# A change to a kernel

A Trainium2 kernel in Tile. Each change is traced through the code before it is run; then its result is given, and at the end why.

## The inputs

From the reference program:

~~~python
D_MODEL = 2048
BATCH = 1
SEQ = 512
DEPTH = 1
CTX_LEN = 256
GRID_W = 64
N_HEADS = 8
N_KV_HEADS = 2
HEAD_DIM = 128
GROUP = N_HEADS // N_KV_HEADS
ATTN_WIDTH = N_HEADS * HEAD_DIM
KV_WIDTH = N_KV_HEADS * HEAD_DIM
CONV_WIDTH = D_MODEL - ATTN_WIDTH
CONV_GROUPS = 16
CONV_K = 3
IN_WIDTH = ATTN_WIDTH + 2 * KV_WIDTH + 3 * CONV_WIDTH
D_FF = 5632
ROPE_THETA = 10000.0
ROPE_AXIS_DIM = HEAD_DIM // 2
Q_BLOCK = 128
EPS = 1e-6
N_MOD = 6
kernel_name = "hybrid_gqa_shortconv_convffn_dit"
_drawn_inputs = setup_inputs
def setup_inputs(seed: int = 0) -> dict:
    key = jax.random.key(seed)
    ks = jax.random.split(key, 20)
    f32 = jnp.float32
    nrm = lambda k, s, sc: jax.random.normal(k, s, f32) * sc
    return {
        "x": nrm(ks[0], (BATCH, SEQ, D_MODEL), 1.0),
        "c": nrm(ks[1], (BATCH, D_MODEL), 1.0),
        "ctx": nrm(ks[2], (BATCH, CTX_LEN, D_MODEL), 1.0),
        "c_ctx": nrm(ks[3], (D_MODEL,), 1.0),
        "w_ada": nrm(ks[4], (DEPTH, D_MODEL, N_MOD * D_MODEL), 0.5 * D_MODEL ** -0.5),
        "b_ada": nrm(ks[5], (DEPTH, N_MOD * D_MODEL), 0.01),
        "norm1_w": 1.0 + nrm(ks[6], (DEPTH, D_MODEL), 0.02),
        "w_in": nrm(ks[7], (DEPTH, D_MODEL, IN_WIDTH), D_MODEL ** -0.5),
        "q_norm_w": 1.0 + nrm(ks[8], (DEPTH, HEAD_DIM), 0.02),
        "k_norm_w": 1.0 + nrm(ks[9], (DEPTH, HEAD_DIM), 0.02),
        "conv_w": nrm(ks[10], (DEPTH, CONV_K, CONV_WIDTH), CONV_K ** -0.5),
        "attn_out_norm_w": 1.0 + nrm(ks[11], (DEPTH, ATTN_WIDTH), 0.02),
        "conv_out_norm_w": 1.0 + nrm(ks[12], (DEPTH, CONV_WIDTH), 0.02),
        "w_o": nrm(ks[13], (DEPTH, D_MODEL, D_MODEL), D_MODEL ** -0.5),
        "norm2_w": 1.0 + nrm(ks[14], (DEPTH, D_MODEL), 0.02),
        "w_ffn_up": nrm(ks[15], (DEPTH, D_MODEL, 2 * D_FF), D_MODEL ** -0.5),
        "ffn_conv_w": nrm(ks[16], (DEPTH, CONV_K, 2 * D_FF), CONV_K ** -0.5),
        "w_ffn_down": nrm(ks[17], (DEPTH, D_FF, D_MODEL), D_FF ** -0.5),
        "final_norm_w": 1.0 + nrm(ks[18], (D_MODEL,), 0.02),
    }
def setup_inputs(seed=0):
    import zlib
    import numpy as np
    out = dict(_drawn_inputs(seed))
    spreads = {}
    factors = {'b_ada': 3.565,
     'norm1_w': 7.475,
     'q_norm_w': 8.0,
     'k_norm_w': 8.0,
     'attn_out_norm_w': 8.0,
     'conv_out_norm_w': 8.0,
     'norm2_w': 8.0,
     'final_norm_w': 2.844}
    for name, (base, spread) in spreads.items():
        noise = np.random.default_rng([zlib.crc32(name.encode()), seed]).standard_normal(out[name].shape)
        drawn = base * np.exp(spread * noise) if base else spread * noise
        out[name] = __import__('jax').numpy.asarray(drawn.astype(out[name].dtype))
    for name, factor in factors.items():
        out[name] = (out[name] * factor).astype(out[name].dtype)
    return out
~~~

## The kernel

This version passes the check below.

~~~python
import math
from contextlib import ExitStack
import numpy as np
import concourse.bass as bass
import concourse.tile as tile
from concourse import mybir
from concourse._compat import with_exitstack
F32 = mybir.dt.float32
F32R = mybir.dt.float32r
AF = mybir.ActivationFunctionType
ALU = mybir.AluOpType
MUL, ADD, SUB, POW = ALU.mult, ALU.add, ALU.subtract, ALU.pow
P = 128
D = 2048
KT = D // P
T = 512
NT = T // P
C = 256
S = T + C
H = 8
HKV = 2
GRID_W = 64
DFF = 5632
FT = DFF // P
CH = 4
EPS = 1e-6
THETA = 10000.0
COLS = [
    ("b_ada", 96), ("norm1_w", 16), ("norm2_w", 16), ("final_norm_w", 16),
    ("q_norm_w", 1), ("k_norm_w", 1), ("attn_out_norm_w", 8), ("conv_out_norm_w", 8),
    ("conv_w", 24), ("ffn_conv_w", 264),
]
COFF = {}
_o = 0
for _n, _w in COLS:
    COFF[_n] = _o
    _o += _w
NCOL = _o
def r(ap):
    return ap.bitcast(F32R)
@with_exitstack
def tile_hybrid_block(ctx: ExitStack, tc: tile.TileContext, a: dict, out: bass.AP):
    nc = tc.nc
    pe, act, dve, pool, sp = nc.tensor, nc.scalar, nc.vector, nc.gpsimd, nc.sync
    PS = bass.MemoryType.PSUM
    cp = ctx.enter_context(tc.tile_pool(name="cp", bufs=1))
    sm = ctx.enter_context(tc.tile_pool(name="sm", bufs=4))
    wp = ctx.enter_context(tc.tile_pool(name="wp", bufs=3))
    hx = ctx.enter_context(tc.tile_pool(name="hx", bufs=40))
    tp = ctx.enter_context(tc.tile_pool(name="tp", bufs=7))
    dp = ctx.enter_context(tc.tile_pool(name="dp", bufs=1, space=bass.MemoryType.DRAM))
    def big(name):
        return hx.tile([P, T], F32, tag="hx", name=name)
    def tmp(name, n=T):
        return tp.tile([P, T], F32, tag="t", name=name)[:, :n]
    cols = cp.tile([P, NCOL], F32, name="cols")
    sp.dma_start(out=cols, in_=a["cols"])
    ident = cp.tile([P, P], F32, name="ident")
    sp.dma_start(out=ident, in_=a["ident"])
    def col(name, i):
        o = COFF[name] + i
        return cols[:, o:o + 1]
    ones = cp.tile([P, P], F32, name="ones")
    dve.memset(ones, 1.0)
    half = cp.tile([P, 8], F32, name="half")
    dve.memset(half, -0.5)
    sel = cp.tile([P, H, H], F32, name="sel")
    dve.memset(sel, 0.0)
    for h in range(H):
        dve.memset(sel[:, h, h:h + 1], 1.0)
    mod = cp.tile([P, 96], F32, name="mod")
    modc = cp.tile([P, 32], F32, name="modc")
    sil = cp.tile([P, D], F32, name="sil")
    rstd_c = cp.tile([P, T], F32, name="rstd_c")
    accs = cp.tile([P, T], F32, name="accs")
    kraw = [cp.tile([P, T], F32, name=f"kraw{i}") for i in range(HKV)]
    cacc, rcx = kraw[0][:, :C], kraw[0][:, C:]
    acca, rstd_a = kraw
    xp = dp.tile([P, KT, T], F32, name="xp")
    yd = dp.tile([P, 8, T], F32, name="yd")
    warm = sm.tile([P, 8], F32, tag="warm", name="warm", bufs=1)
    pool.tensor_tensor(out=warm, in0=ones[:, :8], in1=half, op=POW)
    def split_w(wr, n, eng=None):
        wh = wp.tile([P, 1024], F32, tag="wh", name="wh")
        wl = wp.tile([P, 1024], F32, tag="wl", name="wl")
        act.copy(r(wh[:, :n]), wr[:, :n])
        (eng or dve).tensor_tensor(out=r(wl[:, :n]), in0=wr[:, :n], in1=wh[:, :n], op=SUB)
        return wh, wl
    behind = [None]
    def fetch_w(dst, src):
        behind[0] = sp.dma_start(out=dst, in_=src).ins.name
    def fetch(dst, src):
        i = sp.dma_start(out=dst, in_=src).ins
        if behind[0] is not None:
            tc.add_manual_dep(i, behind[0], mybir.DependencyInfo(
                mybir.DependencyClass.NoSync, mybir.DependencyReason.DATA), reason="pace")
    def load_w(src, n, eng=None):
        wr = wp.tile([P, 1024], F32, tag="wr", name="wr", bufs=4)
        fetch_w(wr[:, :n], src)
        return split_w(wr, n, eng)
    def mm3(ps, wh, wl, xh, xl, start, stop):
        pe.matmul(ps, r(wh), r(xh), start=start, stop=False)
        pe.matmul(ps, r(wh), r(xl), start=False, stop=False)
        pe.matmul(ps, r(wl), r(xh), start=False, stop=stop)
    def matvec(src, s, dst, tile_, eng=None, add=None):
        acc = sm.tile([P, 2], F32, tag="acc", name="acc")
        for i in range(2):
            wr = tile_()
            fetch(wr, src[:, 1024 * i:1024 * (i + 1)])
            si = s[:, i * 1024:(i + 1) * 1024]
            if eng is None:
                dve.tensor_tensor_reduce(out=wr, in0=wr, in1=si, op0=MUL, op1=ADD,
                                         scale=1.0, scalar=0.0, accum_out=acc[:, i:i + 1])
            else:
                eng.tensor_tensor(out=wr, in0=wr, in1=si, op=MUL)
                act.activation(wr, wr, AF.Identity, accum_out=acc[:, i:i + 1])
        if add is None:
            dve.tensor_tensor(out=dst, in0=acc[:, 0:1], in1=acc[:, 1:2], op=ADD)
        else:
            dve.scalar_tensor_tensor(out=dst, in0=acc[:, 0:1], scalar=acc[:, 1:2], in1=add,
                                     op0=ADD, op1=ADD)
    def ada(j, s, dst, tile_, eng=None):
        matvec(a["w_ada"][j], s, dst, tile_, eng, col("b_ada", j))
    def scale1(dst, w):
        dve.tensor_scalar(out=dst, in0=dst, scalar1=1.0, scalar2=w, op0=ADD, op1=MUL)
    def rstd_cols(src, n, width):
        v = sm.tile([P, 16], F32, tag="rv", name="rv")[:, :n]
        dve.tensor_scalar(out=v, in0=src, scalar1=1.0 / width, scalar2=EPS, op0=MUL, op1=ADD)
        q = sm.tile([P, 16], F32, tag="rq", name="rq")[:, :n]
        for i in range(0, n, 8):
            e = min(i + 8, n)
            pool.tensor_tensor(out=q[:, i:e], in0=v[:, i:e], in1=half[:, :e - i], op=POW)
        return q
    def spread(q, nt, psb):
        dg = tmp("dg", nt * P)
        for t in range(nt):
            dve.tensor_scalar(out=dg[:, t * P:(t + 1) * P], in0=ident, scalar1=q[:, t:t + 1],
                              scalar2=None, op0=MUL)
        pe.matmul(psb, ones, dg, start=True, stop=True)
    def rstd_bcast(acc, nt, width, psum, dst):
        ps = psum("st")
        for t in range(nt):
            pe.matmul(ps[:, 2 * t:2 * t + 2], acc[:, t * P:(t + 1) * P], ones[:, :2],
                      start=True, stop=True)
        q = rstd_cols(ps[:, 0:2 * nt:2], nt, width)
        spread(q, nt, ps[:, :nt * P])
        act.copy(dst, ps[:, :nt * P])
    def shift_split(t, bias, hi, lo):
        act.activation(r(hi), t, AF.Identity, bias=bias)
        dve.scalar_tensor_tensor(out=r(lo), in0=t, scalar=bias, in1=hi, op0=ADD, op1=SUB)
    def conv3(dst, src, w, w0, w1, w2):
        act.activation(dst, src, AF.Identity, scale=w1)
        n = w
        dve.scalar_tensor_tensor(out=dst[:, 1:n], in0=src[:, :n - 1], scalar=w0,
                                 in1=dst[:, 1:n], op0=MUL, op1=ADD)
        dve.scalar_tensor_tensor(out=dst[:, :n - 1], in0=src[:, 1:n], scalar=w2,
                                 in1=dst[:, :n - 1], op0=MUL, op1=ADD)
    def add_square(acc, src, first, n=T, eng=None):
        if first:
            act.activation(acc, src, AF.Square)
        else:
            s = tmp("sq", n)
            act.activation(s, src, AF.Square)
            (eng or pool).tensor_tensor(out=acc, in0=acc, in1=s, op=ADD)
    arx = ctx.enter_context(ExitStack())
    arp = arx.enter_context(tc.tile_pool(name="arp", bufs=3, side="right"))
    def ar_tile():
        return arp.tile([P, 1024], F32, tag="ar", name="ar")
    def wr_tile():
        return wp.tile([P, 1024], F32, tag="wr", name="wr", bufs=4)
    psx = ctx.enter_context(ExitStack())
    psA = psx.enter_context(tc.tile_pool(name="psA", bufs=8, space=PS, reuse_waits="tile"))
    def psum(name):
        return psA.tile([P, T], F32, tag="ps", name=name)
    def load_silu(dst, src):
        rows = [wr_tile() for _ in range(2)]
        for i in range(2):
            sp.dma_start(out=rows[i][0:1, :],
                         in_=src[i * 1024:(i + 1) * 1024].rearrange("(o k) -> o k", o=1))
        for j in range(4):
            ps = psum("cb")
            pe.matmul(ps, ones[0:1, :], rows[j // 2][0:1, (j % 2) * T:(j % 2 + 1) * T],
                      start=True, stop=True)
            act.activation(dst[:, j * T:(j + 1) * T], ps, AF.Silu)
    hh = [big(f"hh{k}") for k in range(KT)]
    hl = [big(f"hl{k}") for k in range(KT)]
    qraw = [None] * H
    NQ = 7
    with tc.tile_pool(name="xpl", bufs=16) as xpl:
        load_silu(sil, a["c"])
        xt = []
        acc, rx = kraw[1], rstd_c
        def sh1(k):
            ada(k, sil, mod[:, k:k + 1], ar_tile)
        g0 = [psum(f"g0_{i}") for i in range(NQ)]
        for k in range(KT):
            x = xpl.tile([P, T], F32, tag="x", name="x")
            fetch(x, a["x"][:, k])
            xt.append(x)
            sc = mod[:, 16 + k:17 + k]
            ada(16 + k, sil, sc, ar_tile)
            scale1(sc, col("norm1_w", k))
            act.activation(r(hh[k]), x, AF.Identity, scale=sc)
            dve.scalar_tensor_tensor(out=r(hl[k]), in0=x, scalar=sc, in1=hh[k], op0=MUL, op1=SUB)
            wh, wl = load_w(a["w_g0"][k], NQ * P, pool)
            add_square(acc, x, k == 0, eng=dve)
            for i in range(NQ):
                sl = slice(i * P, (i + 1) * P)
                mm3(g0[i], wh[:, sl], wl[:, sl], hh[k], hl[k], k == 0, k == KT - 1)
        sh1(0)
        rstd_bcast(acc, NT, D, psum, rx)
        for i in range(NQ):
            qraw[i] = big(f"q{i}")
            dve.tensor_tensor(out=qraw[i], in0=g0[i], in1=rx, op=MUL)
        g0 = [psum(f"g1_{i}") for i in range(7)]
        for k in range(KT):
            if k + 1 < KT:
                sh1(k + 1)
            t = tmp("hm")
            dve.scalar_tensor_tensor(out=t, in0=xt[k], scalar=mod[:, 16 + k:17 + k], in1=rx,
                                     op0=MUL, op1=MUL)
            shift_split(t, mod[:, k:k + 1], hh[k], hl[k])
            wh, wl = load_w(a["w_g1"][k], 7 * P, pool)
            for i in range(7):
                sl = slice(i * P, (i + 1) * P)
                mm3(g0[i], wh[:, sl], wl[:, sl], hh[k], hl[k], k == 0, k == KT - 1)
    ab = ctx.enter_context(ExitStack())
    kvp = ab.enter_context(tc.tile_pool(name="kvp", bufs=1, reuse_waits="tile"))
    cs = kvp.tile([P, T], F32, name="cs")
    sn = kvp.tile([P, T], F32, name="sn")
    Kh = [kvp.tile([P, S], F32, name=f"Kh{i}") for i in range(HKV)]
    Kl = [kvp.tile([P, S], F32, name=f"Kl{i}") for i in range(HKV)]
    Vh = kvp.tile([P, S // P, HKV * P], F32, name="Vh")
    Vl = kvp.tile([P, S // P, HKV * P], F32, name="Vl")
    qs = kvp.tile([P, NT, H], F32, name="qs")
    qsn = kvp.tile([P, NT, H], F32, name="qsn")
    qb = kvp.tile([P, H], F32, name="qb")
    with tc.tile_pool(name="scp", bufs=1, reuse_waits="tile") as scp:
        shb = scp.tile([P, D], F32, tag="row", name="shb")
        for j in range(4):
            ps = psum("shb")
            spread(mod[:, 4 * j:4 * j + 4], 4, ps)
            act.copy(shb[:, j * T:(j + 1) * T], ps)
        silc = scp.tile([P, D], F32, tag="row", name="silc")
        fillers = []
        def fill(n):
            for _ in range(n):
                if fillers:
                    fillers.pop(0)()
        def ctx_stat(k):
            x = tmp("cx", C)
            sp.dma_start(out=x, in_=a["ctx"][:, k])
            add_square(cacc, x, k == 0, C)
        def ada_c(j):
            ada(j, silc, modc[:, j:j + 1], ar_tile, pool if j % 2 else None)
            if j >= 16:
                scale1(modc[:, j:j + 1], col("norm1_w", j - 16))
        for i in range(NQ):
            fillers.append(lambda i=i: matvec(a["w_qt"][i], shb, qb[:, i:i + 1], ar_tile))
        fillers.append(lambda: load_silu(silc, a["c_ctx"]))
        for j in range(32):
            fillers.append(lambda j=j: ada_c(j))
            if j % 2:
                fillers.append(lambda j=j: ctx_stat(j // 2))
        for j in range(32, 38):
            fillers.append(lambda j=j: ada(j, sil, mod[:, j:j + 1], ar_tile, pool if j % 2 else None))
        def conv_group(g, pb, pc, ph):
            c = tmp("cc")
            act.copy(c, pc)
            dve.tensor_tensor(out=c, in0=c, in1=ph, op=MUL)
            u = tmp("cu")
            conv3(u, c, T, col("conv_w", g), col("conv_w", 8 + g), col("conv_w", 16 + g))
            dve.tensor_tensor(out=u, in0=u, in1=pb, op=MUL)
            add_square(accs, u, g == 0)
            sp.dma_start(out=yd[:, g], in_=u)
        def project(m):
            ps = psum("pj")
            for hf in range(2):
                wh, wl = load_w(a["w_in"][m, :, hf * 1024:(hf + 1) * 1024], 1024)
                for kk in range(8):
                    k = hf * 8 + kk
                    sl = slice(kk * P, (kk + 1) * P)
                    mm3(ps, wh[:, sl], wl[:, sl], hh[k], hl[k], k == 0, k == KT - 1)
            return ps
        def tables(w):
            sp.dma_start(out=cs, in_=a["cos"])
            sp.dma_start(out=sn, in_=a["sin"])
            act.activation(cs, cs, AF.Identity, scale=w)
            act.activation(sn, sn, AF.Identity, scale=w)
        def rope(src, dst, eng):
            t2 = tmp("r2")
            for qd in range(4):
                i0, o0 = qd * 32, (qd ^ 1) * 32
                eng.tensor_tensor(out=t2[o0:o0 + 32, :], in0=src[i0:i0 + 32, :],
                                  in1=sn[i0:i0 + 32, :], op=MUL)
            eng.tensor_tensor(out=dst, in0=src, in1=cs, op=MUL)
            eng.tensor_tensor(out=dst, in0=dst, in1=t2, op=ADD)
        def head_rows(sqs, n):
            ps = psum("hr")
            nh = len(sqs)
            for i, s in enumerate(sqs):
                pe.matmul(ps[:nh, :n], sel[:, i, :nh], s, start=i == 0, stop=i == nh - 1)
            rows = tmp("rows", n)
            act.copy(rows[:nh], ps[:nh, :n])
            pt = psum("ht")
            for t in range(n // P):
                pe.transpose(pt[:, t * nh:(t + 1) * nh], rows[:nh, t * P:(t + 1) * P],
                             ident[:nh, :nh])
            return pt
        kst = []
        def k_evac(i, ps):
            act.copy(kraw[i], ps)
            s = tmp("ksq")
            act.activation(s, ps, AF.Square)
            kst.append(s)
        def q_finish(h):
            if h >= H:
                return
            q = tmp("qf")
            if h < NQ:
                act.activation(q, qraw[h], AF.Identity, bias=qb[:, h:h + 1])
            else:
                act.copy(q, qraw[h])
            s = tmp("qsq")
            act.activation(s, q, AF.Square)
            rope(q, qraw[h], pool)
            pe.matmul(hr[:H, :], sel[:, h, :], s, start=h == 0, stop=h == H - 1)
        def k_finish():
            tables(col("k_norm_w", 0))
            pt = head_rows(kst, T)
            q = rstd_cols(pt[:, :8], 8, P)
            for i in range(HKV):
                t = tmp("kr")
                rope(kraw[i], t, pool)
                psb = psum("kb")
                spread(q[:, i:8:2], NT, psb)
                dve.tensor_tensor(out=t, in0=t, in1=psb, op=MUL)
                act.copy(r(Kh[i][:, :T]), t)
                dve.tensor_tensor(out=r(Kl[i][:, :T]), in0=t, in1=Kh[i][:, :T], op=SUB)
        k_evac(0, g0[6])
        ps = project(9)
        conv_group(0, g0[0], g0[1], g0[2])
        fill(3)
        k_evac(1, ps)
        ps = project(7)
        conv_group(1, g0[3], g0[4], g0[5])
        fill(3)
        qraw[7] = big("q7")
        act.copy(qraw[7], ps)
        k_finish()
        for g in range(2, 8):
            pc = project(20 + g)
            if g == 3:
                tables(col("q_norm_w", 0))
                hr = psum("qr")
            if g >= 3:
                q_finish(2 * g - 6)
            fill(3)
            ph = project(28 + g)
            if 3 <= g < 7:
                q_finish(2 * g - 5)
            fill(3)
            pb = project(12 + g)
            fill(3)
            conv_group(g, pb, pc, ph)
        pv = [psum(f"v{t}") for t in range(NT)]
        for ch in range(4):
            wh, wl = load_w(a["w_v"][:, ch * 1024:(ch + 1) * 1024], 1024)
            for kk in range(4):
                k = ch * 4 + kk
                sl = slice(kk * 256, (kk + 1) * 256)
                for t in range(NT):
                    ts = slice(t * P, (t + 1) * P)
                    o = pv[t][:, :256]
                    pe.matmul(o, r(hh[k][:, ts]), r(wh[:, sl]), start=k == 0, stop=False)
                    pe.matmul(o, r(hh[k][:, ts]), r(wl[:, sl]), start=False, stop=False)
                    pe.matmul(o, r(hl[k][:, ts]), r(wh[:, sl]), start=False, stop=k == KT - 1)
        def v_evac(t, ps):
            act.copy(r(Vh[:, t, :]), ps[:, :256])
            dve.tensor_tensor(out=r(Vl[:, t, :]), in0=ps[:, :256], in1=Vh[:, t, :], op=SUB)
        for t in range(NT):
            v_evac(t, pv[t])
        fill(100)
        rstd_bcast(cacc, C // P, D, psum, rcx)
        rstd_bcast(accs, NT, 1024, psum, rstd_c)
        pck = [psum(f"ck{i}") for i in range(HKV)]
        pcv = [psum(f"cv{i}") for i in range(C // P)]
        def ctx_kv(k2):
            wh, wl = load_w(a["w_kv"][k2], 1024)
            for kk in range(2):
                k = k2 * 2 + kk
                x = tmp("cx", C)
                sp.dma_start(out=x, in_=a["ctx"][:, k])
                dve.scalar_tensor_tensor(out=x, in0=x, scalar=modc[:, 16 + k:17 + k], in1=rcx,
                                         op0=MUL, op1=MUL)
                hc = tmp("hc")
                hi, lo = hc[:, :C], hc[:, C:]
                shift_split(x, modc[:, k:k + 1], hi, lo)
                for i in range(HKV):
                    sl = slice(kk * 512 + i * P, kk * 512 + (i + 1) * P)
                    mm3(pck[i][:, :C], wh[:, sl], wl[:, sl], hi, lo, k == 0, k == KT - 1)
                sl = slice(kk * 512 + 256, kk * 512 + 512)
                for t in range(C // P):
                    ts = slice(t * P, (t + 1) * P)
                    o = pcv[t][:, :256]
                    pe.matmul(o, r(hi[:, ts]), r(wh[:, sl]), start=k == 0, stop=False)
                    pe.matmul(o, r(hi[:, ts]), r(wl[:, sl]), start=False, stop=False)
                    pe.matmul(o, r(lo[:, ts]), r(wh[:, sl]), start=False, stop=k == KT - 1)
        def ctx_finish():
            for t in range(C // P):
                v_evac(NT + t, pcv[t])
            sqs = []
            for i in range(HKV):
                s = tmp("csq", C)
                act.activation(s, pck[i][:, :C], AF.Square)
                sqs.append(s)
            pt = head_rows(sqs, C)
            q = rstd_cols(pt[:, :4], 4, P)
            for i in range(HKV):
                psb = psum("kb")
                spread(q[:, i:4:2], C // P, psb[:, :C])
                kb = tmp("kbs", C)
                act.copy(kb, psb[:, :C])
                t = tmp("kct", C)
                dve.scalar_tensor_tensor(out=t, in0=pck[i][:, :C], scalar=col("k_norm_w", 0),
                                         in1=kb, op0=MUL, op1=MUL)
                act.copy(r(Kh[i][:, T:]), t)
                dve.tensor_tensor(out=r(Kl[i][:, T:]), in0=t, in1=Kh[i][:, T:], op=SUB)
        for k2 in range(KT // 2):
            ctx_kv(k2)
        ctx_finish()
        rows = tmp("rows")
        act.copy(rows[:H], hr[:H, :])
        pt = psum("qt")
        for t in range(NT):
            pe.transpose(pt[:, t * H:(t + 1) * H], rows[:H, t * P:(t + 1) * P], ident[:H, :H])
        for t in range(NT):
            q = rstd_cols(pt[:, t * H:(t + 1) * H], H, P)
            dve.tensor_scalar(out=qs[:, t, :], in0=q, scalar1=P ** -0.5, scalar2=None, op0=MUL)
            dve.tensor_scalar(out=qsn[:, t, :], in0=q, scalar1=-(P ** -0.5), scalar2=None, op0=MUL)
    psx.close()
    with tc.tile_pool(name="psS", bufs=2, space=PS, reuse_waits="tile") as psS, \
            tc.tile_pool(name="psB", bufs=1, space=PS, reuse_waits="tile") as psB, \
            tc.tile_pool(name="pp", bufs=4, reuse_waits="tile") as pp:
        def psum(name, bufs=1):
            return psB.tile([P, T], F32, tag=name, name=name, bufs=bufs)
        ch_, cl_ = [], []
        for g in range(8):
            hi, lo = big("ch"), big("cl")
            y = tmp("y")
            sp.dma_start(out=y, in_=yd[:, g])
            act.activation(r(hi), y, AF.Identity, scale=col("conv_out_norm_w", g))
            dve.scalar_tensor_tensor(out=r(lo), in0=y, scalar=col("conv_out_norm_w", g),
                                     in1=hi, op0=MUL, op1=SUB)
            ch_.append(hi)
            cl_.append(lo)
        ah, al = [], []
        units = [(h, pr) for h in range(H) for pr in range(2)]
        qhl, probs = {}, {}
        def split_q(h):
            qh, ql = tmp("qh"), tmp("ql")
            act.copy(r(qh), qraw[h])
            pool.tensor_tensor(out=r(ql), in0=qraw[h], in1=qh, op=SUB)
            qhl[h] = (qh, ql)
        def scores(u):
            h, pr = units[u]
            kv = h // (H // HKV)
            qh, ql = qhl[h]
            probs[u] = []
            for tt in range(2):
                t = pr * 2 + tt
                ts = slice(t * P, (t + 1) * P)
                sc = psS.tile([P, 2 * T], F32, tag="sc", name="sc")
                for o, n in ((0, T), (T, C)):
                    sl = slice(o, o + n)
                    pe.matmul(sc[:, sl], r(qh[:, ts]), r(Kh[kv][:, sl]), start=True, stop=False)
                    pe.matmul(sc[:, sl], r(qh[:, ts]), r(Kl[kv][:, sl]), start=False, stop=False)
                    pe.matmul(sc[:, sl], r(ql[:, ts]), r(Kh[kv][:, sl]), start=False, stop=True)
                st = sm.tile([P, 4], F32, tag="st4", name="st4", bufs=8)
                dve.reduce_max(out=st[:, 0:1], in_=sc[:, :S], axis=mybir.AxisListType.X)
                dve.tensor_tensor(out=st[:, 1:2], in0=st[:, 0:1], in1=qsn[:, t, h:h + 1], op=MUL)
                p_ = pp.tile([P, S], F32, tag="p", name="p")
                act.activation(p_, sc[:, :S], AF.Exp, bias=st[:, 1:2], scale=qs[:, t, h:h + 1],
                               accum_out=st[:, 2:3])
                dve.reciprocal(st[:, 3:4], st[:, 2:3])
                if tt:
                    act.activation(p_, p_, AF.Identity, scale=st[:, 3:4])
                else:
                    dve.tensor_scalar(out=p_, in0=p_, scalar1=st[:, 3:4], scalar2=None, op0=MUL)
                probs[u].append(p_)
        def values(u):
            h, pr = units[u]
            kv = h // (H // HKV)
            Pn = probs.pop(u)
            if pr == 0:
                ah.append(big("ah"))
                al.append(big("al"))
            hi, lo = ah[h], al[h]
            po = psum("po")[:, :256]
            for k2 in range(S // P // 2):
                pt = psum("pt", 2)
                for kk in range(2):
                    for tt in range(2):
                        k = k2 * 2 + kk
                        pe.transpose(pt[:, kk * 256 + tt * P:kk * 256 + (tt + 1) * P],
                                     Pn[tt][:, k * P:(k + 1) * P], ident)
                ph, pl = big("ph"), big("pl")
                act.copy(r(ph), pt)
                dve.tensor_tensor(out=r(pl), in0=pt, in1=ph, op=SUB)
                for kk in range(2):
                    k = k2 * 2 + kk
                    vs = slice(kv * P, (kv + 1) * P)
                    mm3(po, Vh[:, k, vs], Vl[:, k, vs], ph[:, kk * 256:(kk + 1) * 256],
                        pl[:, kk * 256:(kk + 1) * 256], k == 0, k == S // P - 1)
            ts = slice(pr * 256, (pr + 1) * 256)
            add_square(acca[:, ts], po, h == 0, 256)
            act.activation(r(hi[:, ts]), po, AF.Identity, scale=col("attn_out_norm_w", h))
            dve.scalar_tensor_tensor(out=r(lo[:, ts]), in0=po, scalar=col("attn_out_norm_w", h),
                                     in1=hi[:, ts], op0=MUL, op1=SUB)
        split_q(0)
        scores(0)
        for u in range(len(units)):
            if u + 1 < len(units):
                if units[u + 1][1] == 1 and units[u][0] + 1 < H:
                    split_q(units[u][0] + 1)
                scores(u + 1)
            values(u)
        later = [j for k in range(KT) for j in (64 + k, 48 + k)]
        early = list(range(38, 48))
        def ada2(n, eng=None):
            for _ in range(n):
                if later:
                    j = later.pop(0)
                    ada(j, sil, mod[:, j:j + 1], ar_tile, eng)
                    if j >= 64:
                        scale1(mod[:, j:j + 1], col("norm2_w", j - 64))
        for m in range(KT):
            if early:
                j = early.pop(0)
                ada(j, sil, mod[:, j:j + 1], ar_tile, pool if j % 2 else None)
            ps = psum("oc")
            wh, wl = load_w(a["w_o"][m, :, 1024:], 1024, pool)
            for k in range(8):
                sl = slice(k * P, (k + 1) * P)
                mm3(ps, wh[:, sl], wl[:, sl], ch_[k], cl_[k], k == 0, k == 7)
            xr = (cs, sn)[m % 2]
            sp.dma_start(out=xr, in_=a["x"][:, m])
            dve.scalar_tensor_tensor(out=ps, in0=ps, scalar=mod[:, 32 + m:33 + m], in1=rstd_c,
                                     op0=MUL, op1=MUL)
            dve.tensor_tensor(out=xr, in0=ps, in1=xr, op=ADD)
            sp.dma_start(out=xp[:, m], in_=xr)
            ada2(1)
    ab.close()
    psD = ctx.enter_context(tc.tile_pool(name="psD", bufs=8, space=PS, reuse_waits="tile"))
    def psum(name):
        return psD.tile([P, T], F32, tag="ps", name=name)
    xsp = ctx.enter_context(tc.tile_pool(name="xsp", bufs=16, reuse_waits="tile"))
    xs = []
    rstd_bcast(acca, NT, 1024, psum, rstd_a)
    for m in range(KT):
        ps = psum("oa")
        wh, wl = load_w(a["w_o"][m, :, :1024], 1024, pool)
        for k in range(8):
            sl = slice(k * P, (k + 1) * P)
            mm3(ps, wh[:, sl], wl[:, sl], ah[k], al[k], k == 0, k == 7)
        x = xsp.tile([P, T], F32, tag="xs", name="xs")
        sp.dma_start(out=x, in_=xp[:, m])
        dve.scalar_tensor_tensor(out=ps, in0=ps, scalar=mod[:, 32 + m:33 + m], in1=rstd_a,
                                 op0=MUL, op1=MUL)
        dve.tensor_tensor(out=x, in0=ps, in1=x, op=ADD)
        add_square(accs, x, m == 0, eng=dve if m > 12 else pool)
        xs.append(x)
        ada2(1)
    rx2 = rstd_c
    rstd_bcast(accs, NT, D, psum, rx2)
    arx.close()
    fp = ctx.enter_context(tc.tile_pool(name="fp", bufs=8, reuse_waits="tile"))
    def gate(i, pa, pg):
        ua, ug = tmp("ua"), tmp("ug")
        conv3(ua, pa, T, col("ffn_conv_w", i), col("ffn_conv_w", 88 + i),
              col("ffn_conv_w", 176 + i))
        conv3(ug, pg, T, col("ffn_conv_w", 44 + i), col("ffn_conv_w", 132 + i),
              col("ffn_conv_w", 220 + i))
        act.activation(ug, ug, AF.Silu)
        pool.tensor_tensor(out=ua, in0=ua, in1=ug, op=MUL)
        if (i // CH) % 2:
            hi, lo = big("fh"), big("fl")
        else:
            hi = fp.tile([P, T], F32, tag="hid", name="fh")
            lo = fp.tile([P, T], F32, tag="hid", name="fl")
        act.copy(r(hi), ua)
        pool.tensor_tensor(out=r(lo), in0=ua, in1=hi, op=SUB)
        return hi, lo
    hh, hl, hid = [], [], []
    g0 = [psum(f"u0_{i}") for i in range(6)]
    for k in range(KT):
        t = tmp("hm")
        dve.scalar_tensor_tensor(out=t, in0=xs[k], scalar=mod[:, 64 + k:65 + k], in1=rx2,
                                 op0=MUL, op1=MUL)
        hi, lo = big("hh"), big("hl")
        shift_split(t, mod[:, 48 + k:49 + k], hi, lo)
        hh.append(hi)
        hl.append(lo)
        wh, wl = load_w(a["w_u0"][k], 6 * P)
        for i in range(6):
            sl = slice(i * P, (i + 1) * P)
            mm3(g0[i], wh[:, sl], wl[:, sl], hi, lo, k == 0, k == KT - 1)
    for i in range(3):
        hid.append(gate(i, g0[i], g0[3 + i]))
    def up(m):
        ps = psum("up")
        for hf in range(2):
            wh, wl = load_w(a["w_up"][m, :, hf * 1024:(hf + 1) * 1024], 1024)
            for kk in range(8):
                k = hf * 8 + kk
                sl = slice(kk * P, (kk + 1) * P)
                mm3(ps, wh[:, sl], wl[:, sl], hh[k], hl[k], k == 0, k == KT - 1)
        return ps
    def down(c, ts=slice(0, T), last=False):
        n = ts.stop - ts.start
        for m2 in range(KT // 2):
            wh, wl = load_w(a["w_dn"][c, :, m2 * 1024:(m2 + 1) * 1024], 1024)
            for mm in range(2):
                m = m2 * 2 + mm
                ps = psum("dn")[:, :n]
                for kk in range(CH):
                    sl = slice((mm * CH + kk) * P, (mm * CH + kk + 1) * P)
                    hi, lo = hid[c * CH + kk]
                    mm3(ps, wh[:, sl], wl[:, sl], hi[:, ts], lo[:, ts], kk == 0, kk == CH - 1)
                x = xs[m][:, ts]
                dve.scalar_tensor_tensor(out=x, in0=ps, scalar=mod[:, 80 + m:81 + m],
                                         in1=x, op0=MUL, op1=ADD)
                if last:
                    add_square(accs[:, ts], x, m == 0, n, eng=dve if m > 12 else pool)
    g2 = [80 + j for j in range(16)]
    for i in range(3, FT):
        pa = up(i)
        pg = up(FT + i)
        hid.append(gate(i, pa, pg))
        for _ in range(4):
            if g2:
                j = g2.pop(0)
                ada(j, sil, mod[:, j:j + 1], wr_tile)
        if i % CH == 2 and i > CH:
            down(i // CH - 1)
    rf = rstd_c
    for hf in range(2):
        ts = slice(hf * 256, (hf + 1) * 256)
        down(FT // CH - 1, ts, True)
        rstd_bcast(accs[:, ts], 2, D, psum, rf[:, ts])
        for m2 in range(KT // 2):
            t = tmp("of").rearrange("p (a n) -> p a n", a=2)
            for mm in range(2):
                m = m2 * 2 + mm
                x = xs[m][:, ts]
                if m2 % 3 == 2:
                    act.activation(x, x, AF.Identity, scale=col("final_norm_w", m))
                    pool.tensor_tensor(out=t[:, mm], in0=x, in1=rf[:, ts], op=MUL)
                else:
                    dve.scalar_tensor_tensor(out=t[:, mm], in0=x, scalar=col("final_norm_w", m),
                                             in1=rf[:, ts], op0=MUL, op1=MUL)
            sp.dma_start(out=out[:, 2 * m2:2 * m2 + 2, ts], in_=t)
def _pk(w, m_tiles):
    k, m = w.shape
    return w.reshape(k // P, P, m_tiles, m // m_tiles).transpose(2, 1, 0, 3)
def _layout(inputs):
    i = {k: np.asarray(v) for k, v in inputs.items()}
    d = {}
    d["x"] = i["x"][0].T.reshape(KT, P, T).transpose(1, 0, 2)
    d["ctx"] = i["ctx"][0].T.reshape(KT, P, C).transpose(1, 0, 2)
    d["c"] = i["c"][0]
    d["c_ctx"] = i["c_ctx"]
    d["w_ada"] = i["w_ada"][0].T.reshape(96, P, D)
    w_in = i["w_in"][0]
    d["w_in"] = _pk(w_in, 36).reshape(36, P, D)
    t = w_in.reshape(KT, P, 36, P)
    d["w_g0"] = t[:, :, :7].reshape(KT, P, 7 * P)
    d["w_g1"] = t[:, :, [12, 20, 28, 13, 21, 29, 8]].reshape(KT, P, 7 * P)
    d["w_qt"] = w_in[:, :7 * P].T.reshape(7, P, D)
    d["w_v"] = w_in[:, 1280:1536].reshape(KT, P, 256).transpose(1, 0, 2).reshape(P, KT * 256)
    d["w_kv"] = w_in[:, 1024:1536].reshape(KT // 2, 2, P, 512).transpose(0, 2, 1, 3).reshape(KT // 2, P, 1024)
    d["w_o"] = _pk(i["w_o"][0], KT).reshape(KT, P, D)
    w_up = i["w_ffn_up"][0]
    d["w_up"] = _pk(w_up, 88).reshape(88, P, D)
    d["w_u0"] = w_up.reshape(KT, P, 88, P)[:, :, [0, 1, 2, 44, 45, 46]].reshape(KT, P, 6 * P)
    w_dn = i["w_ffn_down"][0]
    d["w_dn"] = w_dn.reshape(FT // CH, CH, P, KT, P).transpose(0, 2, 3, 1, 4).reshape(FT // CH, P, KT * CH * P)
    cs = []
    for n, w in COLS:
        v = i[n]
        if n in ("conv_w", "ffn_conv_w"):
            v = v[0]
        cs.append(v.reshape(w, P).T)
    d["cols"] = np.concatenate(cs, axis=1)
    d["ident"] = np.eye(P, dtype=np.float32)
    hf = P // 4
    freqs = (np.float32(THETA) ** (-np.arange(hf, dtype=np.float32) / np.float32(hf))).astype(np.float32)
    tok = np.arange(T)
    pos = np.stack([tok // GRID_W, tok % GRID_W]).astype(np.float32)
    ang = (pos[:, None, :] * freqs[None, :, None]).astype(np.float32)
    cos, sin = np.cos(ang), np.sin(ang)
    d["cos"] = np.stack([cos, cos], axis=1).reshape(P, T)
    d["sin"] = np.stack([sin, -sin], axis=1).reshape(P, T)
    return {k: np.ascontiguousarray(v, dtype=np.float32) for k, v in d.items()}
def kernel(**inputs):
    import concourse.bacc as _bacc
    import concourse.tile as _tile
    from concourse.bass_utils import run_bass_kernel_spmd as _run
    arrays = _layout(inputs)
    nc = _bacc.Bacc("TRN2", target_bir_lowering=False, num_devices=1)
    feeds, aps = {}, {}
    for name, v in arrays.items():
        feeds[f"in_{name}_dram"] = v
        aps[name] = nc.dram_tensor(f"in_{name}_dram", v.shape, F32, kind="ExternalInput").ap()
    out = nc.dram_tensor("out_0_dram", (P, KT, T), F32, kind="ExternalOutput").ap()
    with _tile.TileContext(nc, schedule_with_timeline_sim=True) as tc:
        tile_hybrid_block(tc, aps, out)
    res = _run(nc, [feeds], core_ids=[0]).results[0]["out_0_dram"]
    res = np.asarray(res).reshape(P, KT, T).transpose(2, 1, 0).reshape(1, T, D)
    return np.ascontiguousarray(res)
~~~

## The check

Each version is built for the chip and then run in the instruction-level simulator with its race detector on. The run must end, and the outputs must be finite and agree with the reference within bounds. A version can fail by a data race, a semaphore race, a deadlock, NaN or inf, wrong values, a read of memory that it has not written, or a refusal by the build. The simulator fills memory that was never written with NaN and refuses most reads of bytes that still belong to an earlier tile. Tile gives a tile its slot at its first write; tiles of one tag take their slots in the order in which the code first writes them, while other ready work may be reordered; a deadlock over slots is found when the kernel is built.

## Change 1, to the kernel above

~~~diff
--- before.py
+++ after.py
@@ -236,12 +236,21 @@
     qsn = kvp.tile([P, NT, H], F32, name="qsn")
     qb = kvp.tile([P, H], F32, name="qb")
     with tc.tile_pool(name="scp", bufs=1, reuse_waits="tile") as scp:
-        shb = scp.tile([P, D], F32, tag="row", name="shb")
-        for j in range(4):
-            ps = psum("shb")
-            spread(mod[:, 4 * j:4 * j + 4], 4, ps)
-            act.copy(shb[:, j * T:(j + 1) * T], ps)
         silc = scp.tile([P, D], F32, tag="row", name="silc")
+        qacc = scp.tile([P, 2, H], F32, tag="qacc", name="qacc")
+        shb = {}
+        def shift_row(i):
+            shb[i] = scp.tile([P, 2 * T], F32, tag="shb", name="shb")
+            for j in range(2):
+                ps = psum("shb")
+                o = 8 * i + 4 * j
+                spread(mod[:, o:o + 4], 4, ps)
+                act.copy(shb[i][:, j * T:(j + 1) * T], ps)
+        def shift_dot(i, h):
+            wr = ar_tile()
+            fetch(wr, a["w_qt"][h, :, 1024 * i:1024 * (i + 1)])
+            dve.tensor_tensor_reduce(out=wr, in0=wr, in1=shb[i], op0=MUL, op1=ADD, scale=1.0,
+                                     scalar=0.0, accum_out=qacc[:, i, h:h + 1])
         fillers = []
         def fill(n):
             for _ in range(n):
@@ -252,16 +261,22 @@
             sp.dma_start(out=x, in_=a["ctx"][:, k])
             add_square(cacc, x, k == 0, C)
         def ada_c(j):
-            ada(j, silc, modc[:, j:j + 1], ar_tile, pool if j % 2 else None)
+            ada(j, silc, modc[:, j:j + 1], ar_tile, pool if j % 3 == 2 else None)
             if j >= 16:
                 scale1(modc[:, j:j + 1], col("norm1_w", j - 16))
-        for i in range(NQ):
-            fillers.append(lambda i=i: matvec(a["w_qt"][i], shb, qb[:, i:i + 1], ar_tile))
-        fillers.append(lambda: load_silu(silc, a["c_ctx"]))
+        load_silu(silc, a["c_ctx"])
+        shift_row(0)
+        dots = [lambda i=i, h=h: shift_dot(i, h) for i in range(2) for h in range(NQ)]
+        dots.insert(NQ, lambda: shift_row(1))
+        dots.append(lambda: dve.tensor_tensor(out=qb, in0=qacc[:, 0, :], in1=qacc[:, 1, :], op=ADD))
         for j in range(32):
             fillers.append(lambda j=j: ada_c(j))
             if j % 2:
                 fillers.append(lambda j=j: ctx_stat(j // 2))
+            elif dots:
+                fillers.append(dots.pop(0))
+        fillers += dots
+        nfill = len(fillers)
         for j in range(32, 38):
             fillers.append(lambda j=j: ada(j, sil, mod[:, j:j + 1], ar_tile, pool if j % 2 else None))
         def conv_group(g, pb, pc, ph):
@@ -348,43 +363,42 @@
         qraw[7] = big("q7")
         act.copy(qraw[7], ps)
         k_finish()
-        for g in range(2, 8):
+        def triplet(g, n):
             pc = project(20 + g)
-            if g == 3:
+            fill(n)
+            ph = project(28 + g)
+            if g == 6:
                 tables(col("q_norm_w", 0))
-                hr = psum("qr")
-            if g >= 3:
-                q_finish(2 * g - 6)
-            fill(3)
-            ph = project(28 + g)
-            if 3 <= g < 7:
-                q_finish(2 * g - 5)
-            fill(3)
+            fill(n)
             pb = project(12 + g)
-            fill(3)
+            fill(n)
             conv_group(g, pb, pc, ph)
-        pv = [psum(f"v{t}") for t in range(NT)]
-        for ch in range(4):
+        for g in range(2, 7):
+            triplet(g, 4)
+        while len(fillers) > 6:
+            fill(1)
+        rstd_bcast(cacc, C // P, D, psum, rcx)
+        pv = [psum(f"v{t}") for t in range(NT // 2)]
+        pck, pcv = psum("ck"), psum("cv")
+        def half_bank(ps, i):
+            return ps[:, i * 256:(i + 1) * 256]
+        def mm3_half(ps, i, wh, wl, xh, xl, k):
+            o = half_bank(ps, i)
+            first, last = k == 0 and i == 0, k == KT - 1 and i == 1
+            pe.matmul(o, r(wh), r(xh), start=first, stop=False, skip_group_check=True)
+            pe.matmul(o, r(wh), r(xl), start=False, stop=False, skip_group_check=True)
+            pe.matmul(o, r(wl), r(xh), start=False, stop=last, skip_group_check=True)
+        def v_chunk(ch):
             wh, wl = load_w(a["w_v"][:, ch * 1024:(ch + 1) * 1024], 1024)
             for kk in range(4):
                 k = ch * 4 + kk
                 sl = slice(kk * 256, (kk + 1) * 256)
                 for t in range(NT):
                     ts = slice(t * P, (t + 1) * P)
-                    o = pv[t][:, :256]
-                    pe.matmul(o, r(hh[k][:, ts]), r(wh[:, sl]), start=k == 0, stop=False)
-                    pe.matmul(o, r(hh[k][:, ts]), r(wl[:, sl]), start=False, stop=False)
-                    pe.matmul(o, r(hl[k][:, ts]), r(wh[:, sl]), start=False, stop=k == KT - 1)
+                    mm3_half(pv[t // 2], t % 2, hh[k][:, ts], hl[k][:, ts], wh[:, sl], wl[:, sl], k)
         def v_evac(t, ps):
-            act.copy(r(Vh[:, t, :]), ps[:, :256])
-            dve.tensor_tensor(out=r(Vl[:, t, :]), in0=ps[:, :256], in1=Vh[:, t, :], op=SUB)
-        for t in range(NT):
-            v_evac(t, pv[t])
-        fill(100)
-        rstd_bcast(cacc, C // P, D, psum, rcx)
-        rstd_bcast(accs, NT, 1024, psum, rstd_c)
-        pck = [psum(f"ck{i}") for i in range(HKV)]
-        pcv = [psum(f"cv{i}") for i in range(C // P)]
+            act.copy(r(Vh[:, t, :]), ps)
+            dve.tensor_tensor(out=r(Vl[:, t, :]), in0=ps, in1=Vh[:, t, :], op=SUB)
         def ctx_kv(k2):
             wh, wl = load_w(a["w_kv"][k2], 1024)
             for kk in range(2):
@@ -398,21 +412,18 @@
                 shift_split(x, modc[:, k:k + 1], hi, lo)
                 for i in range(HKV):
                     sl = slice(kk * 512 + i * P, kk * 512 + (i + 1) * P)
-                    mm3(pck[i][:, :C], wh[:, sl], wl[:, sl], hi, lo, k == 0, k == KT - 1)
+                    mm3_half(pck, i, wh[:, sl], wl[:, sl], hi, lo, k)
                 sl = slice(kk * 512 + 256, kk * 512 + 512)
                 for t in range(C // P):
                     ts = slice(t * P, (t + 1) * P)
-                    o = pcv[t][:, :256]
-                    pe.matmul(o, r(hi[:, ts]), r(wh[:, sl]), start=k == 0, stop=False)
-                    pe.matmul(o, r(hi[:, ts]), r(wl[:, sl]), start=False, stop=False)
-                    pe.matmul(o, r(lo[:, ts]), r(wh[:, sl]), start=False, stop=k == KT - 1)
+                    mm3_half(pcv, t, hi[:, ts], lo[:, ts], wh[:, sl], wl[:, sl], k)
         def ctx_finish():
             for t in range(C // P):
-                v_evac(NT + t, pcv[t])
+                v_evac(NT + t, half_bank(pcv, t))
             sqs = []
             for i in range(HKV):
                 s = tmp("csq", C)
-                act.activation(s, pck[i][:, :C], AF.Square)
+                act.activation(s, half_bank(pck, i), AF.Square)
                 sqs.append(s)
             pt = head_rows(sqs, C)
             q = rstd_cols(pt[:, :4], 4, P)
@@ -422,22 +433,35 @@
                 kb = tmp("kbs", C)
                 act.copy(kb, psb[:, :C])
                 t = tmp("kct", C)
-                dve.scalar_tensor_tensor(out=t, in0=pck[i][:, :C], scalar=col("k_norm_w", 0),
+                dve.scalar_tensor_tensor(out=t, in0=half_bank(pck, i), scalar=col("k_norm_w", 0),
                                          in1=kb, op0=MUL, op1=MUL)
                 act.copy(r(Kh[i][:, T:]), t)
                 dve.tensor_tensor(out=r(Kl[i][:, T:]), in0=t, in1=Kh[i][:, T:], op=SUB)
-        for k2 in range(KT // 2):
-            ctx_kv(k2)
+        hr = psum("qr")
+        for ch in range(4):
+            v_chunk(ch)
+            ctx_kv(2 * ch)
+            ctx_kv(2 * ch + 1)
+            q_finish(2 * ch)
+            q_finish(2 * ch + 1)
+            fill(1)
+        for t in range(NT):
+            v_evac(t, half_bank(pv[t // 2], t % 2))
         ctx_finish()
-        rows = tmp("rows")
-        act.copy(rows[:H], hr[:H, :])
-        pt = psum("qt")
-        for t in range(NT):
-            pe.transpose(pt[:, t * H:(t + 1) * H], rows[:H, t * P:(t + 1) * P], ident[:H, :H])
-        for t in range(NT):
-            q = rstd_cols(pt[:, t * H:(t + 1) * H], H, P)
-            dve.tensor_scalar(out=qs[:, t, :], in0=q, scalar1=P ** -0.5, scalar2=None, op0=MUL)
-            dve.tensor_scalar(out=qsn[:, t, :], in0=q, scalar1=-(P ** -0.5), scalar2=None, op0=MUL)
+        def q_scales():
+            rows = tmp("rows")
+            act.copy(rows[:H], hr[:H, :])
+            pt = psum("qt")
+            for t in range(NT):
+                pe.transpose(pt[:, t * H:(t + 1) * H], rows[:H, t * P:(t + 1) * P], ident[:H, :H])
+            for t in range(NT):
+                q = rstd_cols(pt[:, t * H:(t + 1) * H], H, P)
+                dve.tensor_scalar(out=qs[:, t, :], in0=q, scalar1=P ** -0.5, scalar2=None, op0=MUL)
+                dve.tensor_scalar(out=qsn[:, t, :], in0=q, scalar1=-(P ** -0.5), scalar2=None,
+                                  op0=MUL)
+        q_scales()
+        triplet(7, 1)
+        rstd_bcast(accs, NT, 1024, psum, rstd_c)
     psx.close()
     with tc.tile_pool(name="psS", bufs=2, space=PS, reuse_waits="tile") as psS, \
             tc.tile_pool(name="psB", bufs=1, space=PS, reuse_waits="tile") as psB, \
~~~

### Trace

1. Hunks, in order.
 - `scp`: full-width `shb` goes. `silc` has tag "row" alone, `qacc` [P,2,8] and half-width `shb` [P,1024] are new. `shift_row` and `shift_dot` replace `matvec` for `qb`.
 - Fillers: `load_silu(silc)` and `shift_row(0)` run at once. Dots are interleaved with `ada_c` and `ctx_stat`. The pool is used at `j % 3 == 2`.
 - Groups 2..6 use `triplet(g, 4)`, with `tables` for q at g == 6. `rstd_bcast(cacc)` moves ahead of V.
 - V, ck and cv pack two 256-column groups per PSUM bank through `mm3_half`.
 - V, context and `q_finish` are merged in one loop. `q_scales`, `triplet(7, 1)` and the `accs` rstd come last.

2. Space. Bytes per partition:
 - cp: 1800+512+512+32+256+384+128+8192+2048+2048+4096 = 20008.
 - sm about 928, wp 40960, hx 81920, tp 14336, arp 12288.
 - kvp: 4096+12288+12288+128+128+32 = 28960.
 - scp: 8192+64+4096 = 12352.
 The total is 211752. The usable size is about 208 KiB, leaving about 1,000. The attention phase of the old code, with pp at 12288 in place of scp, stands at 211688, so growth of the peak is 64 bytes. It fits.

3. Slots of "shb", one buffer. `shift_row(0)` writes it, dots 0..6 read it, then `shift_row(1)` sits at index 7 through `dots.insert(NQ, ...)`, followed by the seven dots of i=1. The lambda `shift_dot` looks up `shb[i]` when called, after its write. The second tile waits only for earlier readers. No cycle arises.

4. Filler count. `dots` holds 14 + 1 + 1 = 16 entries and the even j number 16, so all are placed. The list is 32 + 16 + 16 = 64, plus 6 = 70. Popped: 3 + 3 + 5·12 = 66, leaving 4, so `while len(fillers) > 6` does nothing. All 64 are out before `rstd_bcast(cacc...)`. The four `fill(1)` calls take the last ada work, and the q bias sum precedes every `q_finish`. That order closes.

5. PSUM half banks. Does the second group lose or add stale data? For k=0, i=0 the first matmul has `start=True`, which clears the bits of the whole 2 KiB bank over all four quadrants, since M is 128. Group i=1 at k=0 has `start=False` with bits clear in columns 256..511, so it overwrites, and later matmuls add. The Trainium skill's PSUM page gives exactly this idiom: only the first matmul issued in the bank clears, with disjoint columns. TensorE matmuls complete in program order. For V the arguments give hh·wh + hh·wl + hl·wh, the old three terms. Correct.

6. PSUM slots. v0, v1, ck, cv and hr are five long-lived tiles of 8. `head_rows` and the `kb` tiles take the other three in turn. `hr` is first written after v, ck and cv in `q_finish(0)`, and is released by `q_scales` before `triplet(7, 1)`. No deadlock.

7. Who writes `qacc` before the sum? Writers are `accum_out=qacc[:, i, h:h + 1]` with `for h in range(NQ)`, NQ = 7. First trip: column 0 of i=0. Middle: column 6 of i=0, then column 0 of i=1. Last: column 6 of i=1. The tile is `[P, 2, H]` with H = 8, so `qacc[:, 0, 7]` and `qacc[:, 1, 7]` have no writer; no memset exists. The reader is `dve.tensor_tensor(out=qb, in0=qacc[:, 0, :], in1=qacc[:, 1, :], op=ADD)`, which covers all eight columns. Column 7 is therefore read unwritten in every run. The later use `bias=qb[:, h:h + 1]` is guarded by `h < NQ`, so the junk does not reach an output, but the read itself takes place. The old `matvec` wrote `qb` column by column and never touched column 7.

8. What do those bytes hold? If pools stack in order, scp starts near 187112 and `qacc` lies at about 195304, beyond the end of xpl near 190920. The bytes would then be never-written NaN. Under another placement they would be an earlier tile's. Both are an invalid read.

9. `cacc` is `kraw[0][:, :C]`. Is `kraw[0]` free when `ctx_stat(0)` runs? The list begins `ada_c(0)`, dot 0, `ada_c(1)`, `ctx_stat(0)`, `ada_c(2)`, dot 1. The first `fill(3)` pops the first three. The second `fill(3)`, after `project(7)`, pops `ctx_stat(0)`, whose `add_square(cacc, x, True, C)` writes Square(ctx) over `kraw[0][:, 0:256]`. `k_evac(0, g0[6])` put raw K of head 0 there, and `k_finish` reads it afterwards in `rope(kraw[i], t, pool)`. Formerly the first six fillers were `matvec` calls and the ninth onward touched `cacc`.

10. The same place followed on: Tile orders the accesses as written, so no race arises. K head 0 for tokens 0..255 becomes squared context values under rope, while `kst` keeps the true norms. `ctx_stat(0)` is a first write, so `cacc` itself is right at that moment, and rope writes only `t` and its scratch `t2`, leaving `cacc` intact. The keys serving heads 0..3 are finite but wrong, which would show in the output.

11. Other moves. `rcx` is written in `kraw[0][:, C:]` after `k_finish`, so it is free. `tables` for q at g=6 follows K's reads of cs and sn. `accs` gets group 7 before its rstd. `hh` and `hl` stay live until `triplet(7, 1)`, and attention allocates its `big` tiles later. These hold.

12. Weighing. Two faults are certain on every schedule. The unwritten column 7 of `qacc` is met while the kernel runs; the clobbered K shows only when outputs are compared. The forecast is a stop on the read of unwritten memory, with NaN on the way as the nearest alternative label and wrong values behind it.

Verdict before the run: it reads memory that it has not written, or goes out of bounds (chance of passing: 2 in 100).

### Result

The version read memory that it had not written, or went out of bounds.

~~~text
RuntimeError: Attempt to read data for sbuf tensor qacc_1531 (id: 314) accessed memory that's partially uninitialized
~~~

## Trying a fix

Steps 7 and 9 found both faults. The message names `qacc_1531`, partially uninitialized: `H` = 8 columns are read by the sum, while `NQ` = 7 are written. The sum must stop at `NQ`. Separately, the second `fill(3)` must follow `k_finish`, or `ctx_stat(0)` overwrites the raw K in `kraw[0]`.

~~~diff
--- before.py
+++ after.py
@@ -269,5 +269,6 @@
         dots = [lambda i=i, h=h: shift_dot(i, h) for i in range(2) for h in range(NQ)]
         dots.insert(NQ, lambda: shift_row(1))
-        dots.append(lambda: dve.tensor_tensor(out=qb, in0=qacc[:, 0, :], in1=qacc[:, 1, :], op=ADD))
+        dots.append(lambda: dve.tensor_tensor(out=qb[:, :NQ], in0=qacc[:, 0, :NQ],
+                                              in1=qacc[:, 1, :NQ], op=ADD))
         for j in range(32):
             fillers.append(lambda j=j: ada_c(j))
@@ -360,8 +361,8 @@
         ps = project(7)
         conv_group(1, g0[3], g0[4], g0[5])
-        fill(3)
         qraw[7] = big("q7")
         act.copy(qraw[7], ps)
         k_finish()
+        fill(3)
         def triplet(g, n):
             pc = project(20 + g)
~~~

The sum now reads only the 14 written columns, and `qb` column 7 has no reader because of `h < NQ`. The raw K is consumed before `ctx_stat(0)` writes `cacc`. The counts stay 66 popped and 4 left, and no tile grows. The remaining risk is a fault hidden behind the early stop: the half-bank groups or the reordered slot waits. Both look sound by recount, so a pass is likely. Chance of passing: 88 in 100.

The patched version passed the check.

The run confirms that the patched version passes the simulator check; it was not run on a chip. Both hunks were tested together, so the moved `fill(3)` is not proven alone. The patch cures both faults and keeps the change. It gives up only the place of three fillers ahead of `k_finish`. Placing the `ctx_stat` entries behind the first six fillers, but still among the first 66 that are popped before `rstd_bcast(cacc, ...)`, would be another place to mend.

## Why change 1 failed

The rule comes from the check: an input of an elementwise VectorE instruction, like this sum, may not cover bytes that were never written, even when the result computed from them is not used. Before change 1 `matvec` wrote each `qb` column from an `acc` tile whose two columns were both written.

For this read only the checker objects. The add is elementwise, and `q_finish` reads `qb[:, h:h + 1]` only under `h < NQ`, so column 7 reaches no output; a chip was not run.

The second fault follows another rule: a buffer that aliases another may be written only after the last read of the old contents in program order. Tile keeps the order of conflicting accesses as written, so it gives no protection against a write placed too early. Before the change the two `fill(3)` calls ahead of `k_finish` popped six `matvec` fillers, none of which touches `kraw[0]`. By the code the overwrite would give wrong keys on a chip too. No run showed it, because the failing run stopped before any output was compared.

The trace in hindsight. Step 7 decided it and holds.

Step 9 is false in "the ninth onward touched `cacc`". In the old list seven `matvec` calls, `load_silu`, `ada_c(0)` and `ada_c(1)` come first, so `ctx_stat(0)` is the eleventh filler. The conclusion there stands, since only six were popped before `k_finish`.

Step 8 rested on a guess about pool placement; the result settles that unwritten bytes were read.

To carry over. When per-column accumulations are gathered into one tile and then summed in a single instruction, compare the writing loop's bound with the tile's width and the reader's slice. When deferred work is reordered, recount which items run before the last reader of any buffer they alias.
